# A change to a kernel

A Trainium2 kernel in raw Bass. Each change is traced through the code before it is run; then its result is given, and at the end why.

## The inputs

From the reference program:

~~~python
D_MODEL = 1024
BATCH = 1
SEQ = 256
DEPTH = 2
CTX_LEN = 256
GRID_W = 64
EPS = 1e-6
MLSTM_HEADS = 4
MLSTM_HEAD_DIM = D_MODEL // 8
MLSTM_WIDTH = MLSTM_HEADS * MLSTM_HEAD_DIM
MLSTM_CHUNK = 128
FORGET_BIAS = 4.0
SGU_GROUPS = 4
SGU_WIDTH = D_MODEL // 4
SGU_CHUNK = 128
CONV_WIDTH = D_MODEL // 4
CONV_K = 31
MIX_WIDTH = MLSTM_WIDTH + SGU_WIDTH + CONV_WIDTH
FFN_HIDDEN = int(math.ceil(8 * D_MODEL / 3 / 256)) * 256
Q_OFF = 0
K_OFF = MLSTM_WIDTH
V_OFF = 2 * MLSTM_WIDTH
O_OFF = 3 * MLSTM_WIDTH
GATE_OFF = 4 * MLSTM_WIDTH
SGU_OFF = GATE_OFF + 4 * MLSTM_HEADS
CONV_OFF = SGU_OFF + 2 * SGU_WIDTH
IN_COLS = CONV_OFF + 2 * CONV_WIDTH
HEAD_DIM = 64
N_HEADS = D_MODEL // HEAD_DIM
HEADS_A = N_HEADS // 2
HEADS_B = N_HEADS - HEADS_A
GQA_GROUP = 4
KV_A = HEADS_A // GQA_GROUP
KV_B = HEADS_B // GQA_GROUP
WINDOW = 128
Q_BLOCK = 128
HEADS_C = D_MODEL // (2 * HEAD_DIM)
FFN_HIDDEN_2 = ((8 * D_MODEL // 3 + 255) // 256) * 256
ROPE_THETA = 10000.0
NEG_INF = -1e30
def setup_inputs(seed=0):
    out = dict(first_inputs(seed))
    for name, value in second_inputs(seed + 1).items():
        if name != "x":
            out[name + "_2"] = value
    return out
def setup_inputs(seed=0):
    import zlib
    import numpy as np
    out = dict(_drawn_inputs(seed))
    spreads = {}
    factors = {'norm1_g': 5.265,
     'mlstm_g': 8.0,
     'sgu_ln_g': 8.0,
     'sgu_ln_b': 8.0,
     'sgu_b': 8.0,
     'conv_b': 8.0,
     'conv_ln_g': 8.0,
     'conv_ln_b': 8.0,
     'norm2_g': 6.511,
     'final_g': 2.76,
     'norm_mix_w_2': 8.0,
     'norm_ffn_w_2': 6.717,
     'ev_qn_a_2': 8.0,
     'ev_kn_a_2': 8.0,
     'ev_qn_b_2': 8.0,
     'ev_kn_b_2': 8.0,
     'ev_sink_a_2': 8.0,
     'od_qn_2': 8.0,
     'od_kn_2': 8.0,
     'od_lq1_2': 64.0,
     'od_lk1_2': 64.0,
     'od_lq2_2': 4.819,
     'od_lk2_2': 53.261,
     'od_subln_2': 64.0}
    for name, (base, spread) in spreads.items():
        noise = np.random.default_rng([zlib.crc32(name.encode()), seed]).standard_normal(out[name].shape)
        drawn = base * np.exp(spread * noise) if base else spread * noise
        out[name] = __import__('jax').numpy.asarray(drawn.astype(out[name].dtype))
    for name, factor in factors.items():
        out[name] = (out[name] * factor).astype(out[name].dtype)
    return out
~~~

## The kernel

This version passes the check below. Parts that the changes do not touch are left out, as marked.

~~~python
import math
import numpy as np
import concourse.bass as bass
from concourse import mybir
from concourse.alu_op_type import AluOpType as ALU
F32 = mybir.dt.float32
F32R = mybir.dt.float32r
ACT = mybir.ActivationFunctionType
AX = mybir.AxisListType
P = 128
D = 1024
KD = D // P
SEQ = 256
TOK = 2 * SEQ
TC = TOK // P
X, C = slice(0, SEQ), slice(SEQ, TOK)
EPS = 1e-6
GRID_W = 64
HEADS, HD = 4, 128
# ... lines 20 to 39 left out
EVEN_NORMED = (0, 2, 4, 5, 6, 7, 8, 9, 10, 11)
GROUPS, PAIRS = 4, 6
UNITS, AHEAD = GROUPS * PAIRS, 3
# ... lines 43 to 75 left out
    def at(self, part, i):
        return self.sem, self.begin[part] + i + 1
    def end(self, part):
        return self.sem, self.begin[part, "end"]
# ... lines 80 to 82 left out
        self.k, self.c, self.tiles = k, c, c // P
# ... lines 84 to 94 left out
class Plan:
# ... lines 96 to 103 left out
        self.item, self.proj, self.outp, self.gu, self.down = [], {}, {}, {}, {}
# ... lines 105 to 107 left out
        for L in range(4):
# ... lines 109 to 123 left out
        self.run = {(L, r): Run([g for p in pairs for g in self.gu[L, p]], pairs) for L in FAST for r, pairs in enumerate(RUNS)}
# ... lines 125 to 149 left out
        for L, first in ((0, (4, 14)), (2, (4,))):
# ... lines 151 to 160 left out
        for L in FAST:
# ... lines 162 to 220 left out
        at = nc.alloc_sbuf_tensor_at
# ... lines 222 to 299 left out
    def halved(self, part):
        kind, L = part
        place = ("out", L) if kind == "ffn" else ("ffn", L - 1)
        return place if place in HALVED else None
    def column(self, table, at, n=1):
# ... lines 305 to 344 left out
    def raw(self, run, j):
        i, p = run.steps[j]
        k, t = {"P1": (0, 0), "P2": (1, 0), "P3": (1, 0), "P4": (1, 1), "P5": (0, 0), "P6": (0, 0), "P7": (0, 1)}[p]
        return self.weight_sum[:, :, :] if p == "P5" else self.quarter_of(run.items[i], k, t)
# ... lines 349 to 352 left out
        half, c = j % 8 // 4, slice(j % 4 * QUARTER, (j % 4 + 1) * QUARTER)
# ... lines 354 to 360 left out
    def factor(self, p):
        if p in ("P1", "P2", "P3"):
            rows, t = {"P1": (slice(0, 4), X), "P2": (slice(4, 8), X), "P3": (slice(4, 8), C)}[p]
# ... lines 364 to 370 left out
    def signals(self):
# ... lines 372 to 401 left out
        self.square_joined, self.square_added = S("squares_joined", *((p, KD - 1 if p in HALVED else (KD - 2) * n) for p, n in kinds.items())), S(
            "squares_added", *((p, 2 if p in HALVED else n) for p, n in kinds.items()))
# ... lines 404 to 409 left out
        self.norm_t, self.norm_high, self.norm_low = S("inputs_scaled", *normed), S("inputs_high", *normed), S("inputs_low", *normed)
# ... lines 411 to 451 left out
        att, tiles, units = (2, 3), {2: 10, 3: 16}, {2: 64, 3: 16}
        self.v_turned, self.v_tokens = S("values_turned", (2, 2), (3, 8)), S("values_out", (2, 2), (3, 8))
        self.head_sq, self.head_sum = S("head_squares", *((L, tiles[L]) for L in att)), S("head_squares_summed", *((L, tiles[L]) for L in att))
        self.head_root, self.head_scaled = S("head_roots", *((L, 2 * tiles[L]) for L in att)), S("heads_scaled", *((L, tiles[L]) for L in att))
        self.swapped, self.rotated = S("pairs_swapped", *((L, tiles[L]) for L in att)), S("heads_rotated", *((L, 3 * tiles[L]) for L in att))
# ... lines 457 to 466 left out
        self.odd_exp, self.odd_rec, self.odd_second = S("odd_exponentials", (0, 32)), S("odd_reciprocals", (0, 32)), S("odd_second_maps", (0, 16))
        self.odd_mixed, self.odd_flipped, self.odd_keyed = S("odd_maps_mixed", (0, 16)), S("odd_maps_turned", (0, 16)), S("odd_maps_by_key", (0, 16))
        self.odd_prod, self.odd_join, self.odd_set = S("odd_products", (0, 8)), S("odd_products_out", (0, 8)), S("odd_constants_set", (0, 1))
        self.sub_squared, self.sub_clamped, self.sub_mean = S("sub_norm_squares", (0, 8)), S("sub_norm_squares_bounded", (0, 8)), S(
# ... lines 471 to 473 left out
def sync_program(m, sp):
# ... lines 475 to 485 left out
        at = THIRD * (third % 3)
# ... lines 487 to 494 left out
    def weights(g):
        it = m.item[g]
        if g >= SLOTS:
            sp.wait_ge(*m.low_made.at(0, m.item[g - SLOTS].split))
# ... lines 499 to 520 left out
    for g in range(3, len(m.item)):
        for kind, i in m.load_before.get(g, ()):
            if kind == "step":
                step(i)
            elif kind == "block":
# ... lines 526 to 529 left out
        for L in FAST:
            if g == m.down[L, 1][4]:
                tables_again(L)
def pool_program(m, pool):
    yT = m.yT
    def token_sums(L):
        def joined(rows, t):
            return m.h_high[:, rows, t].bitcast(F32), m.h_low[:, rows, t].bitcast(F32)
        def wait(n):
# ... lines 539 to 549 stand in the diff
        wait(5)
        pool.tensor_tensor(raw(1), raw(1), raw(0), ALU.subtract).then_inc(m.token_made.sem, 1)
        wait(6)
        pool.tensor_tensor(raw(3), raw(3), raw(1), ALU.subtract).then_inc(m.token_made.sem, 1)
    def weight_sums(L, r):
        run, key = m.run[L, r], (L, r)
# ... lines 556 to 569 left out
    def low_weights(g, q):
        it = m.item[g]
        w = it.k * it.c
        c = slice(q * w // 2, (q + 1) * w // 2)
        pool.wait_ge(*m.high_made.at(0, it.made + q))
        pool.tensor_tensor(m.w_low[:, g % 2, c], m.ring[:, g % SLOTS, c], m.w_high[:, g % 2, c].bitcast(F32),
                           ALU.subtract).then_inc(m.low_made.sem, 1)
    def even_weights():
        for n in range(UNITS):
            kind = m.even_unit(n)[3]
            pool.wait_ge(*m.even_rec.at(0, n))
            for c in range(1 if kind < 2 else 2):
                t = slice(0, TOK) if kind < 2 else (X, C)[c]
                x = m.PT[:, n % 3, 0, t]
                i = pool.tensor_scalar(x, x, m.ev_rec[:, n % 3, 0, c:c + 1], None, ALU.mult)
            i.then_inc(m.even_weighted[0].sem, 1)
    def mlstm(L):
        nch = N_OUT[L] // P
        pool.wait_ge(*m.k_out.end(L))
        for e in range(10):
# ... lines 590 to 598 left out
            if e in (1, 3):
                low_weights(m.outp[L][1], e // 2)
# ... lines 601 to 614 left out
    def join_halves(place):
        o = m.sq_sum[:, 0, :]
        for k in range(1, KD - 1):
            for n, (t, i) in enumerate(((X, k), (C, k + 2)) if k in LAST else ((slice(0, TOK), k),)):
# ... lines 619 to 627 left out
    for half, t in enumerate((X, C)):
        join_squares(("first", half), t, m.squared if half else m.first_squared)
    for L in range(4):
        n = slice(0, N_OUT[L])
        if L < 2:
            pool.wait_ge(*m.tile_done.at(0, m.item[m.proj[L][-1]].last_tile))
# ... lines 634 to 636 left out
        elif L == 2:
            even_weights()
        joined(("out", L), n)
        if L == 1:
            join_squares("context", C, m.squared)
        if L in FAST:
# ... lines 643 to 645 left out
        if L < 3:
            joined(("ffn", L), n, 2 if L == 1 else 1)
def tensor_program(m, pe):
# ... lines 649 to 658 left out
    def weights(g, half):
        pe.wait_ge(*m.low_made.at(0, m.item[g].made + half))
# ... lines 661 to 697 left out
    def add_squares(place, t, squared=m.squared, banks=(7,)):
# ... lines 699 to 702 left out
        for q, b in enumerate(banks):
            i = n * (KD - 1) + q
            pe.wait_ge(*squared.at(place, i))
            mm(bank[b][:, t], m.mean_d[:, :], yT[:, 2 + i % 4, t], False, True).then_inc(m.square_added.sem, 1)
    def add_half_squares(place, v):
# ... lines 708 to 713 left out
        mm(bank[7][:, t], m.mean_d[:, :], yT[:, 2 + (KD - 1) % 4, t], False, True).then_inc(m.square_added.sem, 1)
# ... lines 715 to 723 left out
    def first_tiles(items, n, place, part, last, first=False):
        for j, k in FIRST_LOADED if first else FIRST:
# ... lines 726 to 729 left out
            if j == 0:
                pe.wait_ge(*m.norm_high.at(part, last(k)))
# ... lines 732 to 736 left out
            if j == 0:
                pe.wait_ge(*m.norm_low.at(part, last(k)))
# ... lines 739 to 742 left out
    def first_halves(items, n, place, part, sums):
# ... lines 744 to 750 left out
        for j, k, v in order:
# ... lines 752 to 762 left out
            pe.wait_ge(*m.norm_low.at(part, KD * v + k))
# ... lines 764 to 791 left out
    def projected_tile(L, e, n, banks=4):
# ... lines 793 to 802 left out
    def mlstm_projection(L):
# ... lines 804 to 812 left out
        pe.wait_ge(*m.norm_low.end(("mix", L)))
# ... lines 814 to 970 left out
    def first_mixed(L):
        n = N_OUT[L]
        for j, i in FIRST:
            k, g = MIXED[i], m.outp[L][j]
# ... lines 975 to 985 left out
            if j == 0:
                pe.wait_ge(*m.y_low.at(L, i))
            for t in range(2):
# ... lines 989 to 995 stand in the diff
        g = m.outp[L][j]
# ... lines 997 to 1004 stand in the diff
        n = N_OUT[L]
        per = n // SEQ
        if L < 2:
            first_mixed(L)
        halved = ("out", L) in HALVED
        for e in range(4 if L < 2 else 0, LAST[0] if halved else KD):
            g, t = m.outp[L][e // 2], e % 2
# ... lines 1012 to 1023 left out
        if halved:
            def product(e, v, x):
                g, t = m.outp[L][e // 2], e % 2
# ... lines 1027 to 1033 left out
            last_halves(("out", L), m.outp[L], product)
# ... lines 1035 to 1041 left out
    def hidden(L, pairs):
        n = N_OUT[L]
        per = n // SEQ
        if pairs[0] == 0:
            if m.halved(("ffn", L)):
                first_halves(m.gu[L, 0], (n, n), lambda j, t: 2 * t + j, ("ffn", L), m.halved(("ffn", L)))
            else:
                first_tiles(m.gu[L, 0], (n, n), lambda j, t: 2 * t + j, ("ffn", L), lambda k: per * (k + 1) - 1)
# ... lines 1050 to 1070 left out
        run, key = m.run[L, r], (L, r)
# ... lines 1072 to 1115 left out
    def down(L, part):
        n, nk, tile0 = N_OUT[L], (12, 10)[part], 12 * part
        per = n // SEQ
        halved = part and ("ffn", L) in HALVED
# ... lines 1120 to 1134 left out
        if halved:
# ... lines 1136 to 1143 left out
            last_halves(("ffn", L), m.down[L, part], product)
    def feed_forward(L):
        n = N_OUT[L]
        hidden(L, range(2 if L in FAST else 6))
        if L in FAST:
            by_quarters(L, 0)
        down(L, 0)
        if L in FAST:
# ... lines 1152 to 1154 left out
        if L == 1:
            add_squares("context", C, banks=(6,))
        down(L, 1)
        if L == 1:
            add_squares(("ffn", L), X, banks=(7, 5))
            modulate("norm", "ffn", 1)
            keep_busy(6, 4)
        elif ("ffn", L) in HALVED:
            modulate("norm", "ffn", L)
        elif L < 3:
            add_squares(("ffn", L), slice(0, n))
            if L == 0:
                modulate("norm", "ffn", 0)
# ... lines 1168 to 1170 left out
    def even_tokens(i):
        pe.wait_ge(*m.projected.at(2, 2 * i + 1))
        if i:
            pe.wait_ge(*m.head_root.at(2, 0))
# ... lines 1175 to 1177 left out
    def even_head_sums(i):
# ... lines 1179 to 1181 left out
        if i >= 2:
            pe.wait_ge(*m.head_root.at(2, 2 * (i - 2)))
        mm(bank[5 + i % 2][:, :], m.halves[:, :], m.ev_sq[:, i % 2, :], True, True).then_inc(m.head_sum.sem, 1)
    def even_swap(i):
        tile = EVEN_TILES[EVEN_NORMED[i]]
        pe.wait_ge(*m.head_scaled.at(2, i))
        if i:
            pe.wait_ge(*m.rotated.at(2, 3 * (i - 1)))
        mm(bank[7][:, X], m.swap[:, :], big[:, tile, X], True, True).then_inc(m.swapped.sem, 1)
# ... lines 1191 to 1196 stand in the diff
            pe.wait_ge(*m.even_exp.at(0, 2 * (n - (1 if n < AHEAD else 2)) + 1))
        for half in range(2):
            ps, b, key = slice(64 * half, 64 * half + 64), bank[base + half], m.even_key(a, kv, half)
            if kind < 2:
                i = mm(b[:, :], big[ps, tile, kind * P:(kind + 1) * P], key, True, a == 1, shared=True)
            else:
                for c in range(2):
                    i = mm(b[:, c * SEQ:(c + 1) * SEQ], big[ps, tile, (2 + c) * P:(3 + c) * P], key[:, C], True, True)
        if a == 0 and kind < 2:
            at = (1 - kind) * P
            for half in range(2):
                i = mm(bank[base + half][:, at:at + P], m.unit[:, :], m.mask[:, kind, :], False, True, shared=True)
        i.then_inc(m.even_scores.sem, 1)
    def even_flip(n):
        for half in range(2):
# ... lines 1212 to 1217 stand in the diff
    def even_product(n):
        a, kv, t, kind = m.even_unit(n)
        tile = n // 3
        num = bank[4 + 2 * (tile % 2)]
        if kind == 0 and tile >= 2:
            pe.wait_ge(*m.y_low.at(2, tile - 2))
        for half in range(2):
            pe.wait_ge(*m.even_keyed[half].at(0, n))
        maps = m.ev_AT[n % 2]
        for k in range(TC if kind < 2 else 2):
            for half in range(2):
                o = slice(64 * half, 64 * half + 64)
                v = m.ev_v[:, a, k if kind < 2 else 2 + k, 64 * kv:64 * kv + 64]
                if kind < 2:
                    i = mm(num[o, kind * P:(kind + 1) * P], v, maps[:, half, k * P:(k + 1) * P], k == 0, k == 3, shared=True)
                else:
                    i = mm(num[o, C].rearrange("p (c q) -> p c q", c=2), v,
                           maps[:, half, :].rearrange("p (c k q) -> p k c q", c=2, k=2)[:, k, :, :], k == 0, k == 1, shared=True)
        i.then_inc(m.even_prod.sem, 1)
    def even_projection(L):
# ... lines 1238 to 1240 left out
        for e in range(4, 14):
# ... lines 1242 to 1248 left out
            if 5 <= e and e - 1 in EVEN_NORMED:
                even_head_sums(EVEN_NORMED.index(e - 1))
            if 6 <= e and e - 2 in EVEN_NORMED:
                even_swap(EVEN_NORMED.index(e - 2))
            if e in (8, 10, 12):
                if e == 8:
                    pe.wait_ge(*m.keys_spread.at(L, 1))
                    pe.wait_ge(*m.rotated.at(L, 3 * 2 + 2))
                even_scores(e // 2 - 4)
    def even_mixer(L):
        even_projection(L)
# ... lines 1260 to 1266 stand in the diff
            if n < UNITS:
                even_flip(n)
            if n:
# ... lines 1270 to 1279 left out
    def odd_head_sums(i):
        n = SEQ if ODD_TILES[ODD_NORMED[i]] < 8 else TOK
        pe.wait_ge(*m.head_sq.at(3, i))
        if i:
            pe.wait_ge(*m.head_root.at(3, 2 * (i - 1)))
        mm(bank[5][:, 0:n], m.halves[:, :], m.od_sq[:, i % 2, 0:n], True, True).then_inc(m.head_sum.sem, 1)
    def odd_swap(i):
        pe.wait_ge(*m.head_scaled.at(3, i))
        if i:
            pe.wait_ge(*m.rotated.at(3, 3 * (i - 1)))
        mm(bank[7][:, X], m.swap[:, :], big[:, ODD_TILES[ODD_NORMED[i]], X], True, True).then_inc(m.swapped.sem, 1)
    def odd_scores(x):
        h, c = divmod(x, 2)
        if c == 0:
            pe.wait_ge(*m.rotated.at(3, 3 * (4 * (h // 2) + 2 + h % 2) + 2))
# ... lines 1295 to 1307 left out
    def odd_product(h):
        pe.wait_ge(*m.v_tokens.at(3, h | 1 if h < 4 or h == 6 else h))
        pe.wait_ge(*m.odd_keyed.at(0, 2 * h + 1))
        if h == 4:
            pe.wait_ge(*m.rotated.end(3))
# ... lines 1313 to 1317 left out
    def sub_mean(h):
        pe.wait_ge(*m.sub_clamped.at(0, h))
        if h == 4:
            pe.wait_ge(*m.odd_exp.end(0))
        q = 32 * (h % 4)
        mm(bank[(5, 2)[h // 4]][q:q + 32, 0:SEQ], m.mean_d[:, 0:32], m.sub_sq[:, h, :], True, True).then_inc(m.sub_mean.sem, 1)
# ... lines 1324 to 1338 left out
    def odd_projection(L):
# ... lines 1340 to 1342 left out
        for e in range(4, 24):
# ... lines 1344 to 1361 left out
            if e == 21:
                pe.wait_ge(*m.head_root.end(L))
                for h in range(4):
                    sub_mean(h)
            if e == 23:
                sub_spread(0)
    def odd_mixer(L):
# ... lines 1369 to 1374 left out
        odd_product(6)
        odd_flip(14)
        for h in (4, 5):
# ... lines 1378 to 1390 stand in the diff
    pe.wait_ge(*m.columns_in.end(0))
    pe.wait_ge(*m.consts.end(0))
    first_turn(0)
    first_piece(3)
    add_squares(("first", 0), X, m.first_squared)
    add_squares(("first", 1), C)
    first_turn(1)
    keep_busy(6, 8)
    for L in range(2):
# ... lines 1400 to 1409 left out
def vector_program(m, dve):
# ... lines 1411 to 1414 left out
    def low_weights(g, halves=range(2)):
        it = m.item[g]
        w = it.k * it.c
        for q in halves:
            c = slice(q * w // 2, (q + 1) * w // 2)
            dve.wait_ge(*m.high_made.at(0, it.made + q))
            tt(m.w_low[:, g % 2, c], m.ring[:, g % SLOTS, c], m.w_high[:, g % 2, c].bitcast(F32), ALU.subtract).then_inc(m.low_made.sem, 1)
    def next_weights(g):
        if g + 1 < len(m.item):
            low_weights(g + 1)
# ... lines 1425 to 1430 left out
        l4, at = third // 3, 16 * (third % 3)
# ... lines 1432 to 1437 left out
        l4, at = third // 3, 16 * (third % 3)
# ... lines 1439 to 1463 left out
        at, s = ((N1, 8), (N2, 32))[which]
# ... lines 1465 to 1468 left out
    def normed(which, L, n, place, second, also=None, halves=range(1, 2)):
        part, per = (("mix", "ffn")[which], L), n // SEQ
# ... lines 1471 to 1475 left out
        def low(i):
# ... lines 1477 to 1479 left out
            muladd(m.h_low[:, k, t], m.t_[:, k % 2, t], m.mods[:, L, v, 24 * which + k:24 * which + k + 1],
                   m.h_high[:, k, t].bitcast(F32), ALU.add, ALU.subtract).then_inc(m.norm_low.sem, 1)
        made = 0
        for i in range(KD * per):
# ... lines 1484 to 1492 left out
            if k >= 2:
                dve.wait_ge(*m.norm_low.at(part, i - 2 * per))
# ... lines 1495 to 1502 left out
    def normed_halves(which, L, place, first, second, last):
        part = (("mix", "ffn")[which], L)
        def scaled(i):
# ... lines 1506 to 1509 left out
            elif k >= 2:
                dve.wait_ge(*m.norm_low.at(part, i - 2))
            muladd(m.t_[:, k % 2, t], xT[:, k, t], m.coef[:, which, v, k:k + 1], rs[:, t], ALU.mult, ALU.mult).then_inc(m.norm_t.sem, 1)
        def low(i):
# ... lines 1514 to 1516 left out
            muladd(m.h_low[:, k, t], m.t_[:, k % 2, t], m.mods[:, L, v, 24 * which + k:24 * which + k + 1],
                   m.h_high[:, k, t].bitcast(F32), ALU.add, ALU.subtract).then_inc(m.norm_low.sem, 1)
# ... lines 1519 to 1542 left out
    def mix_halves(L):
        def add_last():
            dve.wait_ge(*m.tile_done.at(0, m.item[m.down[L - 1, 1][KD - 1]].last_tile))
# ... lines 1546 to 1631 left out
    def conv_taps(L):
# ... lines 1633 to 1635 left out
        rows = SEQ // GRID_W
# ... lines 1637 to 1645 left out
        out, n, before = [], 2, [1] * len(chains_)
# ... lines 1647 to 1662 left out
        for o, i_, t, before, at in taps:
# ... lines 1664 to 1724 left out
    def mlstm(L):
# ... lines 1726 to 1757 left out
        def output_of(e, h, d):
# ... lines 1759 to 1766 left out
            raw = m.hx[:, d, 0:nch, HD:W1].rearrange("p c a -> p (c a)")
# ... lines 1768 to 1770 left out
            muladd(de, raw, -1.0, raw, ALU.mult, ALU.max).then_inc(m.denom.sem, 1)
# ... lines 1772 to 1805 left out
    def add_half(part, f, b, L, gate, v):
        t = (X, C)[v]
        muladd(xT[:, f, t], b[:, t], m.mods[:, L, v, gate + f:gate + f + 1], xT[:, f, t]).then_inc(m.added.sem, 1)
    def mixer_weights(L, e):
        if L == 2 and e == 0 or L >= 2 and e == 2 or e in (4, 6):
            next_weights(m.outp[L][e // 2])
        elif L < 2 and e == 1:
            next_weights(m.outp[L][1])
    def mixer_out(L):
# ... lines 1815 to 1817 left out
        for e in range(LAST[0] if halved else KD):
            g = m.outp[L][e // 2]
            mixer_weights(L, e)
            dve.wait_ge(*m.tile_done.at(0, m.item[g].first_tile + e % 2))
# ... lines 1822 to 1825 left out
        if halved:
# ... lines 1827 to 1830 left out
            dve.wait_ge(*m.tile_done.at(0, m.item[m.outp[L][3]].first_tile))
            add_half(("out", L), LAST[0], m.out_bank(L, LAST[0]), L, 16, 1)
        else:
            low_weights(m.gu[L, 0][1], range(1))
    def low_quarters(L, r, j):
        run = m.run[L, r]
        if j < len(run.steps):
            high, low = m.split(j)
            dve.wait_ge(*m.high_made.at(0, run.made + j))
            tt(low, m.raw(run, j), high.bitcast(F32), ALU.subtract).then_inc(m.low_made.sem, 1)
    def low_tokens(L, n):
        high, low = m.token_sum((0, 1, 3, 2)[n])
        dve.wait_ge(*m.token_high.at(L, n))
        tt(low, m.token_raw((0, 1, 3, 2)[n]), high.bitcast(F32), ALU.subtract).then_inc(m.token_low.sem, 1)
    def by_quarters(L, r):
        run, key = m.run[L, r], (L, r)
        late = None
        def lower(f):
            local = f if r == 0 else f - 12
            dve.wait_ge(*m.hid_high.at(L, f))
            tt(m.a_low[:, local, :], m.prod[:, f % 2, :], m.a_high[:, local, :].bitcast(F32), ALU.subtract).then_inc(m.hid_low.sem, 1)
# ... lines 1852 to 1859 stand in the diff
            q, side = divmod(i, 2)
            o, f = (m.prod if side else m.silu), 2 * run.pairs[q]
            one, three = (m.place(i, x)[:, 0:SEQ] for x in ("P1", "P7"))
# ... lines 1863 to 1870 left out
            elif p == "P5":
                dve.wait_ge(*m.fast_done.at(key, j))
                dve.wait_ge(*m.partial_out.at(key, run.copy[i, "P7"]))
                tt(o[:, 1, C], o[:, 1, C], one, ALU.add).then_inc(m.quarters_added.sem, 1)
            elif p == "P3" and side:
                dve.wait_ge(*m.fast_done.at(key, j))
                dve.wait_ge(*m.fast_silu.at(key, 3 * q + 1))
                tt(o[:, 0, C], m.silu[:, 0, C], one, ALU.mult).then_inc(m.fast_prod.sem, 1)
# ... lines 1879 to 1893 left out
            if j == run.last_in(run.after % 2):
                low_weights(run.after)
        lower(late)
    def hidden(L, pairs):
        n = N_OUT[L]
        for p in pairs:
            gate, up = m.gu[L, p]
            if p:
                next_weights(gate)
            if m.item[up + 1].run:
                for j in range(3):
                    low_tokens(L, j)
                for j in range(FIRST_SPLIT):
                    low_quarters(L, 0, j)
            else:
                next_weights(up)
            for t in range(2):
                f = 2 * p + t
                local = f if p < 6 else f - 12
# ... lines 1913 to 1918 stand in the diff
    def down_halves(L):
        items = m.down[L, 1]
        for f in LAST:
            if f == LAST[0]:
                next_weights(items[f])
            dve.wait_ge(*m.half_done.at(("ffn", L), f - LAST[0]))
# ... lines 1925 to 1928 left out
        dve.wait_ge(*m.tile_done.at(0, m.item[items[LAST[0]]].last_tile))
        add_half(("down", L, 1), LAST[0], bank[LAST[0] % 4], L, 40, 1)
    def down(L, part):
        halved = part and ("ffn", L) in HALVED
        for f in range(LAST[0] if halved else KD):
# ... lines 1934 to 1939 left out
            dve.wait_ge(*m.tile_done.at(0, m.item[g].last_tile))
# ... lines 1941 to 1949 left out
        elif part and L < 3:
            low_weights(m.proj[L + 1][1], range(1))
    def feed_forward(L):
        if m.halved(("ffn", L)):
            last = KD - 1
            def add_last():
                dve.wait_ge(*m.tile_done.at(0, m.item[m.outp[L][3]].last_tile))
                add_half(("out", L), last, m.out_bank(L, last), L, 16, 1)
# ... lines 1958 to 1962 left out
        if L in FAST:
# ... lines 1964 to 1975 left out
    def even_scaled(i, L=2):
        tile = EVEN_TILES[EVEN_NORMED[i]]
        gain = column(L_TAB[L], QN_A if tile < 4 else KN_A if tile == 4 else QN_B if tile < 10 else KN_B)
        dve.wait_ge(*m.head_root.at(L, 2 * i + 1))
        muladd(big[:, tile, :], big[:, tile, :], gain, m.ev_r[:, i % 3, :], ALU.mult, ALU.mult).then_inc(m.head_scaled.sem, 1)
    def even_rotated(i, L=2):
        xx, t1 = big[:, EVEN_TILES[EVEN_NORMED[i]], X], m.ev_t1[:, i % 2, :]
        dve.wait_ge(*m.swapped.at(L, i))
        tt(t1, bank[7][:, X], m.sin[:, :], ALU.mult).then_inc(m.rotated.sem, 1)
        tt(xx, xx, m.cos[:, :], ALU.mult).then_inc(m.rotated.sem, 1)
        dve.wait_ge(*m.rotated.at(L, 3 * i + 1))
        tt(xx, xx, t1, ALU.add).then_inc(m.rotated.sem, 1)
    def even_maximum(n):
        a, kv, t, kind = m.even_unit(n)
        cs, j, base = 1 if kind < 2 else 2, 4 * kv + 2 * t, m.even_bank(n)
# ... lines 1991 to 1994 left out
        for half in range(2):
            s_ = bank[base + half][:, :]
            if kind < 2:
# ... lines 1998 to 2008 left out
    def even_reciprocal(n):
        a, kv, t, kind = m.even_unit(n)
        cs = 1 if kind < 2 else 2
        den = m.ev_den[:, n % 3, :, 0:cs]
        dve.wait_ge(*m.even_exp.at(0, 2 * n + 1))
        if a == 0:
            dve.wait_ge(*m.even_sink.at(0, n))
            tt(den, den, m.ev_sink[:, n % 3, :, 0:cs], ALU.add).then_inc(m.even_sum.sem, 1)
            dve.wait_ge(*m.even_sum.at(0, n))
        if n >= 3:
            for half in range(2):
                dve.wait_ge(*m.even_weighted[half].at(0, n - 3))
        dve.reciprocal(m.ev_rec[:, n % 3, :, 0:cs], den).then_inc(m.even_rec.sem, 1)
# ... lines 2022 to 2026 left out
    def even_low(k, L=2):
# ... lines 2028 to 2033 left out
    def even_projection(L):
        for e in range(14):
            if e < 12:
# ... lines 2037 to 2050 stand in the diff
    def even_mixer(L):
        dve.wait_ge(*m.square_added.at(("ffn", 1), 0))
        ts(rs[:, X], bank[7][:, X], EPS, EPS, ALU.add, ALU.mult).then_inc(m.final_var.sem, 1)
        dve.wait_ge(*m.square_added.at(("ffn", 1), 1))
        dve.wait_ge(*m.final_var.at(0, 0))
        tt(rs[:, X], rs[:, X], bank[5][:, X], ALU.add).then_inc(m.final_var.sem, 1)
        normed(0, L, TOK, ("ffn", 1), m.proj[L][1], "context")
# ... lines 2058 to 2060 left out
        for n in range(UNITS + 3):
            if n + AHEAD < UNITS:
                even_maximum(n + AHEAD)
            if n + 2 < UNITS:
                even_reciprocal(n + 2)
# ... lines 2066 to 2069 left out
    def odd_scaled(i, L=3):
        tile = ODD_TILES[ODD_NORMED[i]]
        n = SEQ if tile < 8 else TOK
        dve.wait_ge(*m.head_root.at(L, 2 * i + 1))
        muladd(big[:, tile, 0:n], big[:, tile, 0:n], column(L_TAB[L], QN_A if tile < 8 else KN_A), m.od_r[:, i % 2, 0:n], ALU.mult,
               ALU.mult).then_inc(m.head_scaled.sem, 1)
    def odd_rotated(i, L=3):
        xx, t1 = big[:, ODD_TILES[ODD_NORMED[i]], X], m.od_t1[:, i % 2, :]
        dve.wait_ge(*m.swapped.at(L, i))
        tt(t1, bank[7][:, X], m.sin[:, :], ALU.mult).then_inc(m.rotated.sem, 1)
        tt(xx, xx, m.cos[:, :], ALU.mult).then_inc(m.rotated.sem, 1)
        dve.wait_ge(*m.rotated.at(L, 3 * i + 1))
        tt(xx, xx, t1, ALU.add).then_inc(m.rotated.sem, 1)
# ... lines 2083 to 2090 left out
    def odd_reciprocals(x):
        r = m.od_rec[:, x % 2, :]
        dve.wait_ge(*m.odd_exp.at(0, 2 * x + 1))
        if x >= 2:
            dve.wait_ge(*m.odd_second.at(0, x - 2))
# ... lines 2096 to 2099 left out
    def odd_mix(x):
        first, second = (m.od_P[:, x % 3, a, :] for a in range(2))
        dve.wait_ge(*m.odd_second.at(0, x))
        muladd(first, first, m.od_rec[:, x % 2, 0:1], second).then_inc(m.odd_mixed.sem, 1)
    def odd_joined(h):
        dve.wait_ge(*m.odd_prod.at(0, h))
        dve.tensor_copy(m.od_o[:, h, :], m.head_out(h)).then_inc(m.odd_join.sem, 1)
    def sub_bounded(h):
        dve.wait_ge(*m.sub_squared.at(0, h))
        ts(m.sub_sq[:, h, :], m.sub_sq[:, h, :], 2.0 ** 120, None, ALU.min).then_inc(m.sub_clamped.sem, 1)
    def sub_norm(b, parts=range(2)):
        ms, ok, ps = m.sub_ms, m.sub_ok, bank[(5, 2)[b]][:, 0:SEQ]
        if 0 in parts:
            dve.wait_ge(*m.sub_mean.at(0, 4 * b + 3))
            if b:
                dve.wait_ge(*m.sub_spread.at(0, 1))
                dve.wait_ge(*m.sub_v.at(0, 4))
            sub_bound(b, ms, ok, ps)
        if 1 in parts:
            sub_factors(b, ms, ok)
# ... lines 2120 to 2135 left out
    def odd_low(u, L=3):
        for h in (2 * u, 2 * u + 1):
            dve.wait_ge(*m.y_high.at(L, h))
            tt(m.h_low[:, h, X], m.od_o[:, h, :], m.h_high[:, h, X].bitcast(F32), ALU.subtract).then_inc(m.y_low.sem, 1)
# ... lines 2140 to 2142 left out
    def odd_projection(L):
        for e in range(24):
# ... lines 2145 to 2147 left out
            if e in (22, 23):
                sub_norm(0, (e - 22,))
# ... lines 2150 to 2155 left out
            if e - 2 in PRODUCTS:
                sub_bounded(PRODUCTS[e - 2])
# ... lines 2158 to 2160 left out
            if e in PRODUCTS:
                odd_joined(PRODUCTS[e])
            if e in SCORES:
                odd_reciprocals(SCORES[e])
    def odd_mixer(L):
# ... lines 2166 to 2169 left out
        else:
            normed(0, L, TOK, ("ffn", 2), m.proj[L][1])
        ts(m.lams[:, 6:7], column(L_TAB[L], SUB), 1.0 - LAM_INIT, None, ALU.mult).then_inc(m.odd_set.sem, 1)
        dve.wait_ge(*m.odd_set.end(0))
        odd_projection(L)
        odd_normalised(0)
# ... lines 2176 to 2194 stand in the diff
            odd_low(u)
    for t, value in ((m.mean_d, 1.0 / D), (m.mean_c, 1.0 / 256), (m.eps, EPS), (m.zrow, 0.0), (m.orow, 1.0), (m.cvec, 0.0),
                     (m.evac_scale, 1.0)):
# ... lines 2198 to 2208 left out
    low_weights(0)
    for L in range(2):
# ... lines 2211 to 2220 left out
def scalar_program(m, act):
# ... lines 2222 to 2225 left out
    def high_weights(g, halves=range(2)):
        it = m.item[g]
# ... lines 2228 to 2234 left out
    def next_weights(g):
        if g + 1 < len(m.item):
# ... lines 2237 to 2255 left out
    def two_squares(f):
        for q in range(2):
            i = 2 * f + q
            if i >= 4:
                act.wait_ge(*m.square_joined.at(("ffn", 1), 2 * max(0, f - 3) + q))
            F(yT[:, 2 + i % 4, X], xT[:, f, X], ACT.Square, scale=column(G_TAB, FINAL_G + f) if q else 1.0).then_inc(m.squared.sem, 1)
    def final_roots():
        act.wait_ge(*m.final_var.end(0))
        F(rs[:, X], rs[:, X], ACT.Ln).then_inc(m.root.sem, 1)
        act.wait_ge(*m.root.at(("ffn", 1), 0))
# ... lines 2266 to 2270 left out
    def rstd(place, t, b=7):
        if place != "first":
            act.wait_ge(*m.square_added.end(place))
# ... lines 2274 to 2276 left out
    def rstd_half(place, v):
        t = (X, C)[v]
        act.wait_ge(*m.square_added.at(place, v))
# ... lines 2280 to 2282 left out
    def square_half(place, k, v):
        part = ("out", place[1]) if place[0] == "out" else ("down", place[1], 1)
        t = (X, C)[v]
# ... lines 2286 to 2294 left out
    def normed(which, L, n, second, halves=range(1, 2)):
        part, per = (("mix", "ffn")[which], L), n // SEQ
# ... lines 2297 to 2313 left out
        at = 24 * (part[0] == "ffn") + k
        F(m.h_high[:, k, t], m.t_[:, k % 2, t], ACT.Identity, bias=m.mods[:, part[1], v, at:at + 1]).then_inc(m.norm_high.sem, 1)
    def normed_halves(which, L, place, first, second, rows=KD):
# ... lines 2317 to 2388 left out
    def projected_tile(L, e, f, o, n, banks=4, **k):
        act.wait_ge(*m.tile_done.at(0, m.item[m.proj[L][e // 2]].first_tile + e % 2))
        F(o, bank[e if e < 4 else e % banks][:, 0:n], f, **k).then_inc(m.projected.sem, 1)
    def mlstm_projection(L):
# ... lines 2393 to 2398 left out
        def next_context():
            act.wait_ge(*m.norm_low.end(("mix", 1)))
            act.dma_start(xT[:, :, C], m.A["p_ctx_2"]).then_inc(m.context_in.sem, 16)
# ... lines 2402 to 2441 left out
    def mlstm(L):
# ... lines 2443 to 2478 left out
        for e in range(10):
# ... lines 2480 to 2489 left out
            if e == 1:
                high_weights(m.outp[L][1])
# ... lines 2492 to 2507 left out
    def mixer_weights(L, e):
        if L == 2 and e == 0 or L >= 2 and e == 2 or e in (4, 6):
            next_weights(m.outp[L][e // 2])
        elif L < 2 and e == 1:
            next_weights(m.outp[L][1])
# ... lines 2513 to 2527 left out
    def high_quarters(L, r, j):
        run, key = m.run[L, r], (L, r)
        if j < len(run.steps):
# ... lines 2531 to 2538 left out
            elif j % 4 == 0:
                act.wait_ge(*m.tile_done.at(0, m.item[run.items[0] - 2 + j // 4].last_tile))
            F(m.split(j)[0], m.raw(run, j), ACT.Copy).then_inc(m.high_made.sem, 1)
    def high_tokens(L, n):
        high, low = m.token_sum((0, 1, 3, 2)[n])
        act.wait_ge(*m.token_made.end(L))
        if n == 3:
            act.wait_ge(*m.tile_done.at(0, m.item[m.gu[L, 1][1]].last_tile))
        F(high, m.token_raw((0, 1, 3, 2)[n]), ACT.Copy).then_inc(m.token_high.sem, 1)
    def by_quarters(L, r):
        run, key = m.run[L, r], (L, r)
        gate_left, late = None, None
        def raised(f, n):
            local = f if r == 0 else f - 12
            act.wait_ge(*m.fast_prod.at(key, n))
            F(m.a_high[:, local, :], m.prod[:, f % 2, :], ACT.Copy).then_inc(m.hid_high.sem, 1)
# ... lines 2555 to 2562 stand in the diff
            q, side = divmod(i, 2)
            f = 2 * run.pairs[q]
            if late is not None:
                raised(*late)
# ... lines 2567 to 2572 left out
            if p in ("P2", "P7", "P6"):
# ... lines 2574 to 2583 left out
                F((m.prod if side else m.silu)[:, t, C if p == "P7" else X], m.place(i, p)[:, 0:SEQ], ACT.Copy).then_inc(m.partial_out.sem, 1)
            elif side == 0 and p == "P1":
                gate_left = 0, X, run.quarter[i, p]
            elif side == 0 and p == "P3":
# ... lines 2588 to 2590 left out
                F(m.silu[:, 0, C], m.place(i, p)[:, 0:SEQ], ACT.Silu).then_inc(m.fast_silu.sem, 1)
# ... lines 2592 to 2601 left out
    def hidden(L, pairs):
        n = N_OUT[L]
        for p in pairs:
            gate, up = m.gu[L, p]
            if p:
                next_weights(gate)
            for t in range(2):
                f = 2 * p + t
                act.wait_ge(*m.tile_done.at(0, m.item[gate].first_tile + t))
# ... lines 2611 to 2613 left out
            if m.item[up + 1].run:
                for j in range(3):
                    high_tokens(L, j)
                for j in range(FIRST_SPLIT):
                    high_quarters(L, 0, j)
            else:
                next_weights(up)
# ... lines 2621 to 2626 stand in the diff
                    if f == 4:
                        act.wait_ge(*m.context_in.end(0))
                    square("context", f - 4, C)
                modulate("hidden", L, f)
    def down(L, part, after=None):
        if part and L < 3 and L != 0:
            ln_exp_tables()
        if part and L == 1:
            rstd("context", C, 6)
        halved = part and ("ffn", L) in HALVED
# ... lines 2637 to 2654 left out
    def feed_forward(L):
        n = N_OUT[L]
        if m.halved(("ffn", L)):
# ... lines 2658 to 2660 left out
        if L in FAST:
# ... lines 2662 to 2676 left out
        down(L, 1, lambda f: square(("ffn", L), f, slice(0, n)))
        if ("ffn", L) not in HALVED:
            rstd(("ffn", L), slice(0, n))
    def even_root(i, L=2):
# ... lines 2681 to 2684 left out
        F(r, bank[5 + i % 2][:, :], ACT.Ln, bias=m.eps[:, :]).then_inc(m.head_root.sem, 1)
        act.wait_ge(*m.head_root.at(L, 2 * i))
        F(r, r, ACT.Exp, scale=-0.5).then_inc(m.head_root.sem, 1)
    def spread_keys(a, L=2):
        act.wait_ge(*m.rotated.at(L, 3 * a + 2))
        for half in range(2):
            F(m.kd[64 * half:64 * half + 64, a, :], big[64 - 64 * half:128 - 64 * half, (4, 10)[a], :],
              ACT.Copy).then_inc(m.keys_spread.sem, 1)
    def even_exponential(n):
        a, kv, t, kind = m.even_unit(n)
# ... lines 2695 to 2698 left out
        for half in range(2):
            for c in range(1 if kind < 2 else 2):
                t_ = slice(0, TOK) if kind < 2 else (X, C)[c]
# ... lines 2702 to 2704 left out
        if a == 0:
            cs = 1 if kind < 2 else 2
# ... lines 2707 to 2710 left out
    def even_weights(n):
        kind = m.even_unit(n)[3]
        act.wait_ge(*m.even_rec.at(0, n))
        for c in range(1 if kind < 2 else 2):
            t = slice(0, TOK) if kind < 2 else (X, C)[c]
            x = m.PT[:, n % 3, 1, t]
            i = F(x, x, ACT.Identity, scale=m.ev_rec[:, n % 3, 1, c:c + 1])
        i.then_inc(m.even_weighted[1].sem, 1)
# ... lines 2719 to 2723 left out
    def even_high(k, L=2):
        act.wait_ge(*m.even_prod.at(0, 3 * k + 2))
        F(m.h_high[:, k, :], bank[4 + 2 * (k % 2)][:, :], ACT.Copy).then_inc(m.y_high.sem, 1)
    def even_projection(L):
        for e in range(13):
# ... lines 2729 to 2731 left out
            if e in EVEN_NORMED:
                i = EVEN_NORMED.index(e)
                if i >= 2:
                    act.wait_ge(*m.head_sum.at(L, i - 2))
                act.wait_ge(*m.projected.at(L, e))
                F(m.ev_sq[:, i % 2, :], big[:, EVEN_TILES[e], :], ACT.Square).then_inc(m.head_sq.sem, 1)
            if e - 1 in EVEN_NORMED:
# ... lines 2739 to 2744 stand in the diff
    def even_mixer(L):
# ... lines 2746 to 2753 stand in the diff
            if n + AHEAD < UNITS:
                even_exponential(n + AHEAD)
            if n + 2 < UNITS:
                even_weights(n + 2)
            if n % 3 == 1 and n > 1:
                even_high(n // 3 - 1)
    def odd_root(i, L=3):
# ... lines 2761 to 2765 left out
        F(r, bank[5][:, 0:n], ACT.Ln, bias=m.eps[:, :]).then_inc(m.head_root.sem, 1)
        act.wait_ge(*m.head_root.at(L, 2 * i))
        F(r, r, ACT.Exp, scale=-0.5).then_inc(m.head_root.sem, 1)
    def odd_keys(x):
        h, c = divmod(x, 2)
        act.wait_ge(*m.odd_flipped.at(0, x))
        if h >= 2:
            act.wait_ge(*m.odd_prod.at(0, h - 2))
        F(m.od_AT[:, h % 2, :, c, :], bank[6][:, :].rearrange("p (k q) -> p k q", k=TC), ACT.Copy).then_inc(m.odd_keyed.sem, 1)
# ... lines 2775 to 2783 left out
    def odd_second(x):
        second = m.od_P[:, x % 3, 1, :]
        act.wait_ge(*m.odd_rec.at(0, 2 * x + 1))
        F(second, second, ACT.Identity, scale=m.od_rec[:, x % 2, 1:2]).then_inc(m.odd_second.sem, 1)
    def odd_step(e):
        if e in SCORES:
            odd_exponential(SCORES[e])
        if e in FLIPS:
            odd_keys(FLIPS[e])
        if e in SCORES:
            odd_second(SCORES[e])
    def odd_projection(L):
        for e in range(24):
# ... lines 2797 to 2810 left out
            if e - 1 in PRODUCTS:
                sub_square(PRODUCTS[e - 1])
# ... lines 2813 to 2816 left out
    def sub_square(h):
        act.wait_ge(*m.odd_join.at(0, h))
        F(m.sub_sq[:, h, :], m.od_o[:, h, :], ACT.Square, scale=2.0 ** -40).then_inc(m.sub_squared.sem, 1)
# ... lines 2820 to 2826 left out
    def odd_mixer(L):
        if m.halved(("mix", L)):
            normed_halves(0, L, m.halved(("mix", L)), m.proj[L][0], m.proj[L][1])
# ... lines 2830 to 2845 stand in the diff
        for u in (2, 3):
            odd_cut(u)
    act.dma_start(cols[:, 0, :], m.A["p_columns"][:, 0, :]).then_inc(m.vectors_in.sem, 16)
# ... lines 2849 to 2852 left out
    act.dma_start(xT[:, :, C], m.A["p_ctx"]).then_inc(m.inputs_in[1], 16)
# ... lines 2854 to 2858 left out
    for k in range(KD):
        square(("first", 1), k, C)
    pair_out(1)
    high_weights(0)
    act.wait_ge(*m.square_added.end(("first", 0)))
    act.wait_ge(*m.square_added.end(("first", 1)))
    rstd("first", slice(0, TOK))
    for L in range(2):
# ... lines 2867 to 2909 left out
def packed(inputs):
    i = inputs
    f = np.float32
    rows = np.zeros((6, P, P), f)
    def put(table, at, a):
        a = a.reshape(-1, P)
        rows[table, at:at + len(a)] = a
    for at, a in ((0, i["c"]), (8, i["c_ctx"]), (16, i["c_2"]), (24, i["c_ctx_2"]), (FINAL_G, i["final_g"])):
        put(0, at, a)
    for l in range(2):
        put(1, 2 * CONV_K * l, i["conv_w"][l])
        t, b_in = 2 + l, i["b_in"][l]
        for at, a in ((B_MOD, i["b_mod"]), (N1, i["norm1_g"]), (N2, i["norm2_g"]), (M_G, i["mlstm_g"]), (SL_G, i["sgu_ln_g"]),
                      (SL_B, i["sgu_ln_b"]), (C_B, i["conv_b"]), (CL_G, i["conv_ln_g"]), (CL_B, i["conv_ln_b"])):
# ... lines 2924 to 2926 left out
        for kind, to in enumerate((0, 64, 32, 96)):
            rows[t, B_GATE, to:to + 4] = b_in[2048 + 4 * kind:2052 + 4 * kind]
        t = 4 + l
        for at, a in ((B_MOD, i["mod_b_2"]), (N1, i["norm_mix_w_2"]), (N2, i["norm_ffn_w_2"])):
            put(t, at, a[l])
    for t, at, a in ((4, QN_A, "ev_qn_a_2"), (4, KN_A, "ev_kn_a_2"), (4, QN_B, "ev_qn_b_2"), (4, KN_B, "ev_kn_b_2"),
                     (5, QN_A, "od_qn_2"), (5, KN_A, "od_kn_2")):
        put(t, at, np.concatenate([i[a][0], i[a][0]]))
    put(5, SUB, i["od_subln_2"][0])
    rows[4, SINK:SINK + 2, 0:4] = i["ev_sink_a_2"][0].reshape(2, 4)
    lam = np.stack([i[a][0] for a in ("od_lq1_2", "od_lk1_2", "od_lq2_2", "od_lk2_2")])
    halves = np.repeat(i["sgu_b"].reshape(2, 2, 2, P), 64, axis=2)
    return {
        "p_columns": np.ascontiguousarray(rows.transpose(2, 0, 1)),
# ... lines 2941 to 2964 left out
~~~

## The check

Each version is built for the chip and then run in the instruction-level simulator with its race detector on. The run must end, and the outputs must be finite and agree with the reference within bounds. A version can fail by a data race, a semaphore race, a deadlock, NaN or inf, wrong values, a read of memory that it has not written, or a refusal by the build. The simulator fills memory that was never written with NaN and refuses most reads of bytes that still belong to an earlier tile.

## Change 1, to the kernel above

~~~diff
--- before.py
+++ after.py
@@ -539,11 +539,12 @@
             pool.wait_ge(*m.token_made.at(L, n))
         raw = m.token_raw
         above, below = slice(0, 4), slice(4, 8)
-        pool.wait_ge(*m.norm_low.end(("ffn", L)))
+        pool.wait_ge(*m.square_added.end(("out", L)))
         pool.wait_ge(*m.tile_done.at(0, m.item[m.outp[L][3]].last_tile))
-        for o, rows, t in ((raw(0), above, X), (raw(2), above, C), (raw(1), below, C), (raw(3), below, X)):
+        for o, rows, t, last in ((raw(0), above, X, 3), (raw(3), below, X, 7), (raw(2), above, C, 11), (raw(1), below, C, 15)):
+            pool.wait_ge(*m.norm_low.at(("ffn", L), last))
             pool.tensor_tensor(o, *joined(rows, t), ALU.add).then_inc(m.token_made.sem, 1)
-        wait(1)
+        wait(2)
         pool.tensor_tensor(raw(0), raw(2), raw(0), ALU.subtract).then_inc(m.token_made.sem, 1)
         wait(4)
         pool.tensor_tensor(raw(2), raw(1), raw(2), ALU.subtract).then_inc(m.token_made.sem, 1)
@@ -989,7 +990,7 @@
                 o = mm(bank[2 * j + t][:, 0:n], hi[:, k, t * P:(t + 1) * P], h_low[:, k, 0:n], False, i == KD - 1)
                 if i == KD - 1:
                     o.then_inc(m.tile_done.sem, 1)
-    def upper_mixed(L, j):
+    def upper_mixed(L, j, tiles):
         n = N_OUT[L]
         pe.wait_ge(*m.odd_exp.end(0))
         pe.wait_ge(*m.v_tokens.end(L))
@@ -997,8 +998,8 @@
         hi, lo = m.parts(g)
         weights(g, 0)
         pe.wait_ge(*m.y_low.at(L, 3))
-        for k in range(KD // 2):
-            for t in range(2):
+        for t in tiles:
+            for k in range(KD // 2):
                 c = slice(t * P, (t + 1) * P)
                 mm3(m.out_bank(L, 2 * j + t)[:, 0:n], (hi[:, k, c], lo[:, k, c]), (h_high[:, k, 0:n], h_low[:, k, 0:n]), k == 0, False)
     def mixer_out(L):
@@ -1191,6 +1192,8 @@
     def even_scores(n):
         a, kv, t, kind = m.even_unit(n)
         tile, base = 6 * a + 2 * kv + t, m.even_bank(n)
+        if n >= AHEAD and kind == 0:
+            pe.wait_ge(*m.rotated.at(2, 3 * (2 + n // 3) + 2))
         if n == 0:
             pe.wait_ge(*m.even_set.end(0))
         elif n != AHEAD:
@@ -1212,6 +1215,10 @@
             pe.wait_ge(*m.even_weighted[half].at(0, n))
             if n:
                 pe.wait_ge(*m.even_keyed[half].at(0, n - 1))
+            elif half == 0:
+                pe.wait_ge(*m.head_root.end(2))
+            else:
+                pe.wait_ge(*m.rotated.at(2, 3 * (len(EVEN_NORMED) - 1)))
             for k in range(TC):
                 i = turn(bank[5 + 2 * half][:, k * P:(k + 1) * P], m.PT[:, n % 3, half, k * P:(k + 1) * P])
             i.then_inc(m.even_flipped.sem, 1)
@@ -1260,7 +1267,6 @@
         pe.wait_ge(*m.projected.end(L))
         pe.wait_ge(*m.mod_out.at(0, m.row_at(8)))
         pe.wait_ge(*m.keys_spread.end(L))
-        pe.wait_ge(*m.rotated.end(L))
         for n in range(UNITS + 1):
             if n + AHEAD < UNITS:
                 even_scores(n + AHEAD)
@@ -1378,13 +1384,15 @@
             sub_mean(h)
         odd_flip(15)
         odd_product(7)
-        for h in (6, 7):
-            sub_mean(h)
-        upper_mixed(L, 0)
+        sub_mean(6)
+        upper_mixed(L, 0, (0,))
+        sub_mean(7)
+        upper_mixed(L, 0, (1,))
+        upper_mixed(L, 1, (0,))
         pe.wait_ge(*m.odd_keyed.end(0))
         for u in (2, 3):
             sub_spread(u)
-        upper_mixed(L, 1)
+        upper_mixed(L, 1, (1,))
     pe.wait_ge(*m.consts.at(0, 7))
     for s in range(3):
         first_piece(s)
@@ -1852,8 +1860,6 @@
             if f % 2:
                 modulate("hidden", L, f - 1)
                 modulate("hidden", L, f)
-        if r == 0:
-            low_tokens(L, 3)
         for j in range(FIRST_SPLIT, LOOK):
             low_quarters(L, r, j)
         for j, (i, p) in enumerate(run.steps):
@@ -1913,6 +1919,8 @@
                 dve.wait_ge(*m.silu_made.at(L, f))
                 dve.wait_ge(*m.tile_done.at(0, m.item[up].first_tile + t))
                 tt(m.prod[:, t, 0:n], m.silu[:, t, 0:n], bank[2 * t + 1][:, 0:n], ALU.mult).then_inc(m.prod_made.sem, 1)
+                if t == 0 and m.item[up + 1].run:
+                    low_tokens(L, 3)
                 dve.wait_ge(*m.hid_high.at(L, f))
                 tt(m.a_low[:, local, 0:n], m.prod[:, t, 0:n], m.a_high[:, local, 0:n].bitcast(F32), ALU.subtract).then_inc(m.hid_low.sem, 1)
                 modulate("hidden", L, f)
@@ -2037,14 +2045,16 @@
                 coming_weights(L, e)
             if e in (2, 4):
                 to_tokens(L, e // 2 - 1, m.ev_v[:, e // 2 - 1, :, :], 7 - e // 2)
+            if e == 12:
+                even_reciprocal(1)
             if 1 <= e and e - 1 in EVEN_NORMED:
                 even_scaled(EVEN_NORMED.index(e - 1))
             if 2 <= e and e - 2 in EVEN_NORMED:
                 even_rotated(EVEN_NORMED.index(e - 2))
             if e in (8, 10, 12):
                 even_maximum(e // 2 - 4)
-            if e in (10, 12):
-                even_reciprocal(e // 2 - 5)
+            if e == 10:
+                even_reciprocal(0)
             if 4 <= e < 12:
                 final_scaled(e - 4)
             modulate("proj", L, e)
@@ -2176,19 +2186,20 @@
         to_tokens(L, 7, m.od_v[:, 7, :, :], 4)
         sub_bounded(4)
         odd_maximum(15)
+        sub_bounded(5)
         odd_mix(14)
-        odd_low(0)
         odd_normalised(1)
         odd_reciprocals(15)
-        sub_bounded(5)
+        odd_joined(6)
         odd_mix(15)
-        odd_joined(6)
+        odd_low(0)
+        sub_bounded(6)
         odd_low(1)
-        low_weights(m.outp[L][1], range(1))
-        sub_bounded(6)
         odd_joined(7)
         sub_bounded(7)
-        sub_norm(1)
+        sub_norm(1, (0,))
+        low_weights(m.outp[L][1], range(1))
+        sub_norm(1, (1,))
         low_weights(m.outp[L][1], range(1, 2))
         for u in (2, 3):
             odd_normalised(u)
@@ -2555,8 +2566,6 @@
             if f % 2:
                 modulate("hidden", L, f - 1)
                 modulate("hidden", L, f)
-        if r == 0:
-            high_tokens(L, 3)
         for j in range(FIRST_SPLIT, LOOK):
             high_quarters(L, r, j)
         for j, (i, p) in enumerate(run.steps):
@@ -2621,6 +2630,8 @@
             for t in range(2):
                 f = 2 * p + t
                 local = f if p < 6 else f - 12
+                if t == 0 and m.item[up + 1].run:
+                    high_tokens(L, 3)
                 act.wait_ge(*m.prod_made.at(L, f))
                 F(m.a_high[:, local, 0:n], m.prod[:, t, 0:n], ACT.Copy).then_inc(m.hid_high.sem, 1)
                 if L == 1 and 4 <= f < 4 + KD:
@@ -2739,6 +2750,9 @@
                 even_root(EVEN_NORMED.index(e - 1))
             if e in (3, 5):
                 spread_keys(e // 2 - 1)
+            if e == 12:
+                for n in range(2):
+                    even_weights(n)
             if e in (8, 10, 12):
                 even_exponential(e // 2 - 4)
             modulate("proj", L, e)
@@ -2746,8 +2760,6 @@
         normed(0, L, TOK, m.proj[L][1])
         final_root()
         even_projection(L)
-        for n in range(2):
-            even_weights(n)
         for n in range(UNITS + 2):
             if n < UNITS:
                 even_keys(n)
@@ -2830,16 +2842,16 @@
         else:
             normed(0, L, TOK, m.proj[L][1])
         odd_projection(L)
+        sub_square(5)
         odd_keys(13)
         odd_exponential(15)
+        odd_second(15)
+        odd_keys(14)
         odd_cut(0)
-        odd_second(15)
-        sub_square(5)
-        odd_keys(14)
+        sub_square(6)
+        odd_keys(15)
         odd_cut(1)
-        odd_keys(15)
         high_weights(m.outp[L][1], range(1))
-        sub_square(6)
         sub_square(7)
         sub_root(1)
         high_weights(m.outp[L][1], range(1, 2))
~~~

### Trace

1. Hunks in order.
- Pool `token_sums`: wait set changed, sums reordered to raw 0, 3, 2, 1, and `wait(1)` becomes `wait(2)`.
- PE `upper_mixed` takes `tiles`, with t outermost.
- PE `even_scores` gains a `rotated` wait for n >= 3 at kind 0.
- PE `even_flip(0)` gains two waits (banks 5 and 7).
- PE `even_mixer` loses `rotated.end`.
- PE odd tail splits `upper_mixed` around `sub_mean(7)` and the spreads.
- Vector and scalar: token sum 3 moves from `by_quarters` into `hidden`, pair 1, t == 0.
- Vector: `even_reciprocal(1)` goes to the front of e == 12. Scalar: `even_weights(0)` and `(1)` move into e == 12.
- Vector and scalar odd tails are reordered.

2. Token sums, order inside the chain. Increments are 0: raw0, 1: raw3, 2: raw2, 3: raw1. `raw(0) = raw(2) - raw(0)` needs indices 0 and 2, and `wait(2)` covers both. Index 5, `raw(2) = raw(1) - raw(2)`, waits for 4, which covers raw1 and the earlier read of raw2. Index 6 waits for 5, and raw0 was finished at 4. Index 7 waits for 6, and raw3 was finished at 1. The Trainium skill's GPSIMD page warns that consecutive Pool instructions are not a barrier between cores; here every overlap has a semaphore wait, and elementwise work stays on each core's own partitions.

3. Do 3, 7, 11, 15 name the right `norm_low` increments? PE's `first_halves` waits `norm_low.at(part, KD * v + k)`, so in the halved form X chunks 0..3 end at 3, X 4..7 at 7, C 0..3 at 11 and C 4..7 at 15. The four tuples match. This needs ("out", L) in HALVED for L in FAST; that table is left out. The unhalved form would give 2k+v and break the waits. The h_high half is covered too, because each `norm_low` instruction reads the same h_high chunk.

4. May raw be written before the norm ends? The placement of `token_raw` is left out. The added `square_added.end(("out", L))` closes PE's reads of the square slots in `yT`, and the retained `tile_done` wait closes the output products' operands. If raw lies on `t_`, it would race; no printed line puts it there. No cycle appears: neither new wait depends on the pool's token work.

5. Token sum 3. Scalar waits `token_made.end` and `tile_done` of `gu[L,1][1].last_tile`, then copies, then waits `prod_made(L,2)`. Vector computes prod for f=2, increments `prod_made`, then in `low_tokens(L,3)` waits `token_high.at(L,3)`. Scalar reaches that copy without needing prod 2. PE's last up tile (bank 3) needs only earlier products and both low halves, already issued. The guard `m.item[up + 1].run` is false for p = 0, so the call happens once per FAST layer. Token indices 0, 1, 2 were issued just before, so the counter order holds. Does the destination share bytes with silu of f=3 or prod of f=2, still live here? The layout is left out; the printed wait speaks of data PE reads. This remains a moderate risk.

6. Even scores. Normed indices 0 and 1 are the keys (`spread_keys` waits 3a+2), and unit 0 already waits for index 2. For n=3 the new wait is 3*3+2, index 3; n=6 gives index 4; n=21 gives 3*9+2 = 29, the last of 30. Kinds 1 and 2 follow their kind 0 on PE, and all eight query tiles are covered, provided EVEN_TILES keeps unit order. Unit 3 still follows `projected.end` for its bank.

7. Even flip. Half 0 writes bank 5, last read by the root of i=8; `head_root.end(2)` covers it and also i=9 in bank 6, which `even_product` for tile 1 uses. Half 1 writes bank 7. Its last reader is the sine product of i=9, rotated index 27, and the wait is `3 * (10 - 1)` = 27, reached when that first instruction completes. The two later rotate operations touch only SBUF. Vector and scalar reach these increments in projection steps 12 and 13, before their mixer loops, so there is no deadlock. Vector's `rotated(9)` needs swap 9, which PE issues at e=13, before the mixer.

8. Even e == 12. Scalar: root(9), weights(0), weights(1), exponential(2). Weights(1) needs `even_rec` 1, issued by vector first at e=12; that needs `even_exp.at(0,3)`, from scalar e=10, which needs maximum(1), vector e=10. Vector then takes scaled(9), needing root(9), which scalar issued before the weights. Maximum(2) follows and exponential(2) comes after it. There is no cycle. Reciprocal(0) at e=10 is unchanged. Weights touch PT slots 0 and 1, half 1, while exponential(2) uses slot 2. Identity is a filler function in every table set.

9. Odd tail, vector against scalar. Scalar sub_square(5) needs joined(5), done in the projection, since only 6 and 7 are joined later. keys(13); exponential(15) needs maximum(15), behind only sub_bounded(4). Vector sub_bounded(5) needs square 5: already first. mix(14), normalised(1), reciprocals(15) needs exponential(15). Scalar second(15) needs those reciprocals. joined(6) needs product(6), hence keys(13) and v token 7: both earlier. mix(15) needs second(15). Scalar keys(14) needs PE flip(14), hence mix(14).

10. Continuing: odd_low(0) needs cut(0), after keys(14). Scalar square(6) needs joined(6). keys(15) needs flip(15), behind sub_mean(4) and (5), whose clamps are done and whose `odd_exp.end` is met. Vector bounded(6), then low(1), needs cut(1) after keys(15). joined(7) needs product(7), which needs `odd_keyed` 15. PE sub_mean(6) needs bounded(6), issued before low(1). upper_mixed(0,(0,)) needs y_low 3, from low(1). sub_mean(7) needs bounded(7), which needs scalar square(7), behind high half 0 only. Nothing waits backwards.

11. upper_mixed(1,(0,)) needs low half 0 of `outp[L][1]`. Vector issues it after `sub_norm(1, (0,))`, whose mean 7 PE has already issued. The printed waits close.

12. PSUM of the moved matmuls. Skipping `odd_keyed.end` costs nothing: product(7) waited for index 15 of 16. Tile 2 now precedes sub_spread, so it must avoid bank 2 while vector reads the means; tile 0 now precedes the wait reaching joined(7), so it must avoid `head_out(7)`. `out_bank` and `head_out` are left out. The waits on `odd_exp.end` and `v_tokens.end` point to score and token banks, and tile 3 stays after the spreads. Each output still starts at k == 0 and keeps its k order, so accumulation is intact.

13. Weighing: no cycle and no miscount shows. The riskiest new access is flip(0) into bank 7 without `rotated.end`, closed by the wait at index 27. What remains open is placement in unprinted lines: the banks of tiles 0 and 2, and the bytes of token sum 3. A race there would be the first failure; the forecast is a pass.

Verdict before the run: it passes the check (chance of passing: 77 in 100).

### Result

The version passed the check. It also gave the right result on a Trainium2 chip.

## Why change 1 passed

A near version failed with a data race:

~~~text
RaceCondition: Single-core race (core 0)
READ(big_62) without proper synchronization with prior op WRITE(big_62) which is Pool instruction #58, but this READ is only synchronized with Pool instructions through #57.
Prior Instruction I-872 :  PL TensorTensor wait:S[inputs_low]>=28 out=[dt.float32@big_62_set+5120:[[12288, 128], [1, 1024]]] in=[dt.float32@input_high_66_set+256:[[4096, 128], [512, 4], [1, 256]], dt.float32@input_low_67_set+256:[[4096, 128], [512, 4], [1, 256]]] op=AluOpType.add  update:S[token_sums_made]++1
[cut]
~~~

From that version to this one:

~~~diff
--- before.py
+++ after.py
@@ -545,5 +545,5 @@
             pool.wait_ge(*m.norm_low.at(("ffn", L), last))
             pool.tensor_tensor(o, *joined(rows, t), ALU.add).then_inc(m.token_made.sem, 1)
-        wait(1)
+        wait(2)
         pool.tensor_tensor(raw(0), raw(2), raw(0), ALU.subtract).then_inc(m.token_made.sem, 1)
         wait(4)
~~~

The near version broke at the first difference in the Pool's `token_sums`. The sums are now issued as raw(0), raw(3), raw(2), raw(1), at indices 0 to 3. `raw(0) = raw(2) - raw(0)` therefore needs indices 0 and 2, and `wait(2)` gives both. `wait(4)`, `wait(5)` and `wait(6)` cover the later differences.

The near version kept `wait(1)`, which after the reorder covers only raw(0) and raw(3). The message names the write as Pool instruction #58, I-872. It reads four rows from offset 256 of both inputs, which is `(raw(2), above, C, 11)`. The reader is cut from the message, but the first subtract reads raw(2) behind `wait(1)`, so it is synchronised only through #57, the raw(3) sum, and the one line that differs is its wait. In the old order raw(2) stood at index 1, so `wait(1)` protected it.

The rule applied comes from the message: the checker wants proper synchronization with the Pool's own earlier write, here given by a semaphore wait. The Trainium skill's GPSIMD page says consecutive Pool instructions are no barrier between cores. The near version on a chip: not run.

Elsewhere, PE bank reuse in `even_flip(0)` is held by `head_root.end(2)` and by `rotated` index 27. The new `even_scores` wait covers indices 3 to 9.

The trace in hindsight. Step 2 decided it: indices 0 and 2 against `wait(2)`. Step 9, "behind only sub_bounded(4)", is false: `to_tokens(L, 7, ...)` and `odd_normalised(0)` stand before it too. Step 10, "behind high half 0 only", is false: `odd_keys(15)` and `odd_cut(1)` also precede `sub_square(7)`. Neither makes a cycle. Steps 3, 4, 5 and 12 rest on left-out lines: HALVED, the token layout, RUNS and `out_bank`/`head_out`. The message puts the raw(2) sum in `big_62`, but the kernel places tensors with `alloc_sbuf_tensor_at`, so the name alone does not show that `t_` lies elsewhere; the passing run found no race there. The passing run found no race in step 5's bytes or step 12's banks.

To carry over. When producers that share one counted semaphore are reordered, renumber their increments and check each indexed wait against the new position of every operand it must cover, even on the same Pool queue.
